# Hybrid linear and softmax attention block with product-key expert layer

A Trainium2 kernel in Tile, and a series of changes to it. Each change is traced through the code, then its result is given.

The kernel walks the 1056 rows in the groups of `GROUPS`: `inproj` normalises and projects a group, `attention` mixes linear and softmax heads, and `outproj` picks experts with `top16` and `select`. Rows of the tiles in `DENSE` go through `scatter`, which builds gate matrices with one-hot matmuls and stores them in `gsd`; `dense` then runs every expert over these rows, with operands split into high and low `F32R` parts. The remaining tiles go through `gather`, which fetches expert rows by indirect DMA and combines them on VectorE. Buffers come from tagged pools with a fixed number of slots, and the pools of `mctx` and of `dense` are opened separately. The framework orders reads and writes by tracking every tile access, and a slot is written again only after all accessors of the earlier tile are done.

## The inputs

The reference program's inputs, by name, type and shape:

~~~text
x_prompt: float32 [1, 1024, 1024]
x_sample: float32 [8, 4, 1024]
cache_kv_win: float32 [1, 8, 256, 2, 8, 64]
state_gla: float32 [1, 8, 4, 32, 64]
state_ret: float32 [1, 8, 4, 32, 64]
w_in: float32 [1, 1024, 3088]
w_gate2: float32 [1, 16, 128]
b_gate: float32 [1, 128]
g_gla: float32 [1, 64]
w_out: float32 [1, 1024, 1024]
g_mix: float32 [1, 1024]
g_ffn: float32 [1, 1024]
w_pq: float32 [1, 1024, 2048]
sub_keys: float32 [1, 2, 128, 128]
u_tab: float32 [1, 16384, 1024]
v_tab: float32 [1, 16384, 1024]
g_final: float32 [1024]
~~~

## The kernel

This version passes the check below. Parts that the changes do not touch are left out, as marked.

~~~python
import math
from contextlib import ExitStack
import numpy as np
import concourse.bass as bass
import concourse.tile as tile
from concourse import mybir
F32 = mybir.dt.float32
F32R = mybir.dt.float32r
BF = mybir.dt.bfloat16
I32 = mybir.dt.int32
U32 = mybir.dt.uint32
U16 = mybir.dt.uint16
U8 = mybir.dt.uint8
AF = mybir.ActivationFunctionType
OP = mybir.AluOpType
AX = mybir.AxisListType
PSUM = bass.MemoryType.PSUM
DRAM = bass.MemoryType.DRAM
D = 1024
NP = 1024
NS = 32
NT = NP + NS
EPS = 1e-6
NEG = -1e30
NCAND = 80
GROUPS = [[0], [1, 2], [3, 4], [5, 8], [6, 7]]
ORD = "nkgbq"
ORD0 = "gkqbvo"
ATT0 = 100
DENSE = [2, 3, 4, 5]
TD = sum(32 if t == 8 else 128 for t in DENSE)
TB = 8
EG = 4
EC = 8
PSG = (6, 7)
ATB = 4
NBB = 3
WB = 3
GB = 6
LOW = 10**6
LIN = 2
RB = 4
UB = 3
AB = 1
SCP = -200
O1B = 4
STB = 2
SCB = 1
DP = 3000
DLY = 1
ATTP = 1000
def shape_consts():
    f = np.float32
    c = {}
    c["ident"] = np.eye(128, dtype=f)
    t = np.arange(128)
    tp, tt = t[:, None], t[None, :]
    L = np.zeros((128, 9, 128), f)
    L[:, 0] = tp <= tt
    pm = np.zeros((128, 7, 64), np.int32)
    for s in range(7):
        H = 1 << s
# ... lines 63 to 70 left out
    c["lmat"] = (L / 16.0).astype(f).reshape(128, 9 * 128)
    c["pmask"] = pm.reshape(128, 7 * 64)
    t4 = np.arange(32)
    a, b = t4[:, None], t4[None, :]
# ... lines 75 to 94 left out
    slopes = 2.0 ** (-np.arange(1, 9))
    def bias(dist):
        cnt = ((dist <= 128).astype(int) + ((dist <= 512) & (dist % 4 == 0))
               + ((dist <= 2048) & (dist % 16 == 0)))
        cnt = np.where(dist >= 0, cnt, 0)
        lc = np.where(cnt > 0, np.log(np.maximum(cnt, 1)), NEG)
        return np.stack([np.where(cnt > 0, -s * dist + lc, NEG) for s in slopes])
# ... lines 102 to 124 left out
def build(tc, I, O):
    nc = tc.nc
    ctx = ExitStack()
    V, S, G, PE, SP = nc.vector, nc.scalar, nc.gpsimd, nc.tensor, nc.sync
    mctx = ExitStack()
    con = ctx.enter_context(tc.tile_pool(name="con", bufs=1))
    dr = ctx.enter_context(tc.tile_pool(name="dr", bufs=1, space=DRAM))
    gat = ctx.enter_context(tc.tile_pool(name="gat", bufs=1))
    t4p = {k: mctx.enter_context(tc.tile_pool(name="t_" + k, bufs=1)) for k in ("at", "kv", "nb")}
    big = mctx.enter_context(tc.tile_pool(name="big", bufs=1))
    wp = mctx.enter_context(tc.tile_pool(name="wp", bufs=1))
    t4p["na"] = mctx.enter_context(tc.tile_pool(name="t_na", bufs=1))
    mc = mctx.enter_context(tc.tile_pool(name="mc", bufs=1))
    t4p["st"] = mctx.enter_context(tc.tile_pool(name="t_st", bufs=1))
    sm = mctx.enter_context(tc.tile_pool(name="sm", bufs=1))
    t4p["tk"] = mctx.enter_context(tc.tile_pool(name="t_tk", bufs=1))
    ps = mctx.enter_context(tc.tile_pool(name="ps", bufs=1, space=PSUM))
    loads = []
    def cload(name, shape, src=None, pool=mc):
        x = pool.tile(shape, F32, name="c_" + name)
        loads.append(lambda: SP.dma_start(x, I[name] if src is None else src))
        return x
    def bcast(ap, n):
        return bass.AP(tensor=ap.tensor, offset=ap.offset, ap=[[0, 128], [1, n]])
    ident = cload("ident", [128, 128], pool=con)
    ggla = cload("g_gla", [128, 64], src=bcast(I["g_gla"], 64))
    lmat = cload("lmat", [128, 9 * 128])
    pmask = mc.tile([128, 7 * 64], U8, name="pmask")
    dmat = cload("dmat", [128, 512])
    gqk = cload("gqk", [128, 322])
    headsel = cload("headsel", [128, 4])
    bmask = cload("bmask", [32, 8])
    keysT = cload("keysT", [128, 256])
    wg2b = cload("wg2b", [17, 128])
    iota128 = cload("iota128", [128, 128], pool=con)
    iota16 = con.tile([128, 256], BF, name="iota16")
    iota16v = iota16.rearrange("p (a k) -> p a k", k=16)
    mhalf = con.tile([128, 4], F32, name="mhalf")
    V.memset(mhalf, -0.5)
    x1d = dr.tile([NT, D], F32, name="x1d")
    h2d = dr.tile([NT, D], F32, name="h2d")
    h2Td = dr.tile([128, 8, TD], F32, name="h2Td")
    gsd = dr.tile([TD // TB, 128, 128 * TB], F32, name="gsd")
    gbT = mc.tile([17, 256], F32, name="gbT")
    G.memset(gbT, 1.0)
    sbd = {}
    for nm in ("gla", "ret"):
        sbd[nm] = mc.tile([128, 256], F32, name="sbd_" + nm)
        G.memset(sbd[nm], 0.0)
    def pj():
        return ps.tile([128, 512], F32, name="pj", bufs=2)
    def tq():
        return ps.tile([128, 512], F32, name="tq", bufs=2)
    def sp_():
        return ps.tile([128, 512], F32, name="s", bufs=2)
    def scr_():
        return ps.tile([128, 512], F32, name="scr", bufs=1) if SCB == 1 else pj()
    def sct_():
        return ps.tile([128, 512], F32, name="sct", bufs=SCB)
    def t4(n, tag, bufs):
        x = t4p[tag].tile([128, 1024], F32, name=tag, bufs=bufs)
        return x[:, :n]
    def na(n=1024):
        return t4(n, "na", 4)
    def nb(n=1024):
        return t4(n, "nb", NBB)
    def ta(n=1024):
        return t4(n, "at", ATB)
    def tkv(n=1024):
        return t4(n, "kv", 3)
    def tt(n=1024):
        return t4(n, "tk", 3)
    def consts():
        for f in loads:
            f()
        x0 = nb(256)
        SP.dma_start(x0, I["iota16"])
        V.tensor_copy(iota16, x0)
        x0 = nb(448).bitcast(I32)
        SP.dma_start(x0, I["pmask"])
        V.tensor_copy(pmask, x0)
    def small(shape, dt=F32, name="sm", bufs=4):
        return sm.tile(shape, dt, name=name, bufs=bufs)
    def rstd_of(ss, n, nm):
        r = con.tile([128, 1], F32, name="rs" + nm, bufs=4)
        V.tensor_scalar(ss[:n], ss[:n], EPS, None, op0=OP.add)
        G.tensor_tensor(r[:n], ss[:n], mhalf[:n, :1], op=OP.pow)
        return r
    def rms(x, n, nm, junk):
        ss = con.tile([128, 1], F32, name="ss" + nm, bufs=4)
        S.activation(junk[:n], x, AF.Square, scale=1.0 / 32.0, accum_out=ss[:n])
        return rstd_of(ss, n, nm)
    def rows(t):
        return (NP, NS) if t == 8 else (t * 128, 128)
    def transpose_to(dst, c0, src, n):
        for half in range(2):
            p = pj()
            for k in range(4):
                kt = half * 4 + k
                sx = src[half][:n, k * 128:(k + 1) * 128] if isinstance(src, tuple) else src[:n, kt * 128:(kt + 1) * 128]
                PE.transpose(p[:, k * 128:k * 128 + n], sx, ident[:n, :n])
            S.activation(dst[:, half * 4:half * 4 + 4, c0:c0 + n],
                         p.rearrange("p (k t) -> p k t", t=128)[:, :, :n], AF.Copy)
    peer_q = []
    def f(x):
        return x.bitcast(F32)
# ... lines 231 to 234 left out
    def wtile(src):
        w = wp.tile([128, 1024], F32, name="w", bufs=WB)
        SP.dma_start(w, src)
        return w.rearrange("p (k m) -> p k m", k=8)
    def wn(src):
        r = []
        for q in range(2):
            w = wp.tile([128, 1024], F32, name="w", bufs=WB)
            SP.dma_start(w, src[:, q * 1024:(q + 1) * 1024])
            w = w.rearrange("p (k m) -> p k m", k=4)
            r += [w[:, k] for k in range(4)]
        return r
    class Grp:
        def __init__(self, tiles):
            self.tiles = tiles
            self.T = sum(rows(t)[1] for t in tiles)
            self.off, c = {}, 0
            for t in tiles:
                self.off[t] = c
                c += rows(t)[1]
            self.has_s = tiles[-1] == 8
            self.pt = [t for t in tiles if t < 8]
    def inproj(g):
        tiles, T, off, has_s, pt = g.tiles, g.T, g.off, g.has_s, g.pt
        TP = 128 * len(pt)
        hT = wp.tile([128, 8, T], F32, name="hT", bufs=2)
        gmix = na()
        for t in tiles:
            r0, n = rows(t)
            x = na()
            SP.dma_start(x[:n], I["x"][r0:r0 + n])
            if t == tiles[0]:
                SP.dma_start(gmix, bcast(I["g_mix"], D))
            if t == 0:
                consts()
            xn = na()
            rs = rms(x[:n], n, "a", xn)
            V.scalar_tensor_tensor(xn[:n], x[:n], rs[:n], gmix[:n], op0=OP.mult, op1=OP.mult)
            transpose_to(hT, off[t], xn, n)
        qT = big.tile([128, 4, T], F32, name="qT", bufs=2)
        qk = big.tile([128, 4, T], F32, name="qk", bufs=2)
        def proj(w, m, evac):
            p = pj()
            for kt in range(8):
                PE.matmul(p[:m, :T], w[:, kt, :m], hT[:, kt], start=kt == 0, stop=kt == 7)
            evac(p, 0, T)
        def ev_q(pr):
            def f(p, a, b):
                S.activation(qT[:, pr, a:b], p[:, :b - a], AF.Copy, scale=0.125)
            return f
        def ev_k(pr):
            def f(p, a, b):
                k = na(b - a)
                V.tensor_copy(k, p[:, :b - a])
                e = min(b, TP)
                c = pt[0] * 128 + a
                SP.dma_start(O["kT"][pr * 128:(pr + 1) * 128, c:c + e - a], k[:, :e - a])
                if b > TP:
                    SP.dma_start(O["kT"][pr * 128:(pr + 1) * 128, NP:], k[:, TP - a:])
            return f
        def ev_b(i):
            sc = 32 ** -0.5 if i % 2 == 0 else 1.0
            def f(p, a, b):
                S.activation(qk[:, i, a:b], p[:, :b - a], AF.Copy, scale=sc)
            return f
        def ev_g(p, a, b):
            V.tensor_copy(gbT[:16, a:b], p[:16, :b - a])
        nt = len(tiles)
        vv = big.tile([128, nt, 512], F32, name="vv", bufs=2)
        vb, vcc = vv[:, :, :256], vv[:, :, 256:]
        sil = big.tile([128, nt, 512], F32, name="sil", bufs=2)
        def nat(c):
            w = wn(I["w_nat"][c])
            for i, t in enumerate(tiles):
# ... lines 309 to 312 left out
                if c < 2:
                    vt = na(256)
                    S.activation(vt[:n], p[:n, :256], AF.Copy)
                    r0 = rows(t)[0]
                    SP.dma_start(O["v"][r0:r0 + n, c * 256:(c + 1) * 256], vt[:n])
                elif c in (2, 4):
                    S.activation((vb if c == 2 else vcc)[:n, i, :], p[:n, :256], AF.Copy)
                else:
                    th = na(256)
                    S.activation(th[:n], p[:n, :256], AF.Tanh, scale=0.5)
                    dst = sil[:n, i, (c // 2 - 1) * 256:(c // 2) * 256]
                    V.scalar_tensor_tensor(dst, th[:n], 1.0, p[:n, :256], op0=OP.add, op1=OP.mult)
        for x in (ORD0 if tiles[0] == 0 else ORD):
            if x in "nvo":
                for c in {"n": range(6), "v": range(2), "o": range(2, 6)}[x]:
                    nat(c)
            elif x == "g":
                wgb = na(128)
                SP.dma_start(wgb, I["w_gb"])
                proj(wgb.rearrange("p (k m) -> p k m", k=8), 16, ev_g)
            else:
                o, ev = {"k": (4, ev_k), "b": (8, ev_b), "q": (0, ev_q)}[x]
                for i in range(4):
                    proj(wtile(I["w_inT"][o + i]), 128, ev(i))
        g.__dict__.update(qT=qT, qk=qk, vb=vb, vcc=vcc, sil=sil, nt=nt)
        ls = g.ls = sm.tile([128, nt, 128], F32, name="ls", bufs=2)
        z = pj()
        for i, t in enumerate(tiles):
            n = rows(t)[1]
            PE.matmul(z[:n, i * 128:(i + 1) * 128], gbT[:, off[t]:off[t] + n], wg2b, start=True, stop=True)
        segs = ([(0, 128, 0, len(pt))] if pt else []) + ([(0, 32, nt - 1, nt)] if has_s else [])
        l1 = na(nt * 128).rearrange("p (k m) -> p k m", m=128)
        for a, n, i0, i1 in segs:
            zz = z.rearrange("p (k m) -> p k m", m=128)[:n, i0:i1]
            S.activation(l1[:n, i0:i1], zz, AF.Abs)
            S.activation(l1[:n, i0:i1], l1[:n, i0:i1], AF.Exp, scale=-1.0)
            S.activation(l1[:n, i0:i1], l1[:n, i0:i1], AF.Ln, bias=1.0)
            V.scalar_tensor_tensor(ls[:n, i0:i1], zz, 0.0, l1[:n, i0:i1], op0=OP.min, op1=OP.subtract)
    def attention(g):
        tiles, off, has_s, pt = g.tiles, g.off, g.has_s, g.pt
        qT, qk, vb, vcc, sil, nt, ls = g.qT, g.qk, g.vb, g.vcc, g.sil, g.nt, g.ls
        oa = g.oa = big.tile([128, nt, 512], F32, name="oa")
        def post(i, n, bps, cps, diag):
            pp = nb()
            ob, sq, oc = pp[:, :256], pp[:, 256:512], pp[:, 512:768]
            V.tensor_tensor(ob[:n].rearrange("p (h e) -> p h e", h=4),
                            vb[:n, i].rearrange("p (h e) -> p h e", h=4),
                            diag[:n, :, None].to_broadcast([n, 4, 64]), op=OP.mult)
            V.tensor_tensor(ob[:n], ob[:n], bps, op=OP.add)
            S.activation(sq[:n], ob[:n], AF.Square, scale=0.125)
            ms = small([128, 4], name="ms")
            V.tensor_reduce(ms[:n], sq[:n].rearrange("p (h e) -> p h e", h=4), axis=AX.X, op=OP.add)
            V.tensor_scalar(ms[:n], ms[:n], EPS, 4.0, op0=OP.add, op1=OP.mult)
            G.tensor_tensor(ms[:n], ms[:n], mhalf[:n], op=OP.pow)
            V.tensor_tensor(sil[:n, i, :256].rearrange("p (h e) -> p h e", h=4),
                            sil[:n, i, :256].rearrange("p (h e) -> p h e", h=4),
                            ggla[:n, None, :].to_broadcast([n, 4, 64]), op=OP.mult)
# ... lines 370 to 384 left out
            V.tensor_tensor(sil[:n, i, 256:].rearrange("p (h e) -> p h e", h=4),
                            oc[:n].rearrange("p (h e) -> p h e", h=4),
                            mc[:n, :, None].to_broadcast([n, 4, 64]), op=OP.mult)
        def new_state(nm, kd, v, dec, tmp):
            p1 = tq()
            PE.transpose(p1[:, :128], kd, ident)
            kn = small([128, 128], name="kn", bufs=1)
            S.activation(kn, p1[:, :128], AF.Copy)
            p2 = tq()
            PE.matmul(p2[:, :256], kn, v, start=True, stop=True)
            V.tensor_tensor(tmp.rearrange("p (h e) -> p h e", h=4), p2[:, :256].rearrange("p (h e) -> p h e", h=4),
                            headsel[:, :, None].to_broadcast([128, 4, 64]), op=OP.mult)
            V.scalar_tensor_tensor(sbd[nm], sbd[nm], dec, tmp, op0=OP.mult, op1=OP.add)
        def linear(i, t):
            cs = slice(off[t], off[t] + 128)
            E = nb()
            for q in range(2):
                pe_ = sp_()
                PE.matmul(pe_, ls[:, i], lmat[:, q * 512:(q + 1) * 512], start=True, stop=True)
                S.activation(E[:, q * 512:(q + 1) * 512], pe_, AF.Exp)
            pe2 = sp_()
            PE.matmul(pe2[:, :128], ls[:, i], lmat[:, 1024:], start=True, stop=True)
            E3 = E.rearrange("p (l t) -> p l t", t=128)
            Xq, Xk = nb(), nb()
            S.activation(Xk[:, 896:], pe2[:, :128], AF.Exp)
            dec = small([128, 1], name="dec", bufs=1)
            V.tensor_copy(dec, E[:, 127:128])
            V.tensor_tensor(Xq.rearrange("p (l t) -> p l t", t=128), E3,
                            qk[:, 0, None, cs].to_broadcast([128, 8, 128]), op=OP.mult)
            V.tensor_tensor(Xk[:, :896].rearrange("p (l t) -> p l t", t=128), E3[:, 1:],
                            qk[:, 1, None, cs].to_broadcast([128, 7, 128]), op=OP.mult)
            V.tensor_tensor(Xk[:, 896:], Xk[:, 896:], qk[:, 1, cs], op=OP.mult)
            att = E[:, :512]
            G.memset(att, 0.0)
            yield
            for h in range(4):
                dst = sp_()
                hs = slice(32 * h, 32 * h + 32)
                for s in range(7):
                    Hh = 1 << s
                    rhs = Xq[hs, 128 * (1 + s):128 * (2 + s)].rearrange("p (n two h) -> p n two h", two=2, h=Hh)[:, :, 1]
                    PE.matmul(dst[:, s * 64:(s + 1) * 64].rearrange("p (n h) -> p n h", h=Hh),
                              Xk[hs, 128 * s:128 * (s + 1)], rhs, start=True, stop=True,
                              tile_position=(32 * h, 0))
                for s in range(7):
                    Hh = 1 << s
                    o = att[:, h * 128:(h + 1) * 128].rearrange("p (n two h) -> p n two h", two=2, h=Hh)[:, :, 1]
                    V.copy_predicated(o, pmask[:, s * 64:(s + 1) * 64].rearrange("p (n h) -> p n h", h=Hh),
                                      dst[:, s * 64:(s + 1) * 64].rearrange("p (n h) -> p n h", h=Hh))
            qkp = E[:, 768:896]
            V.tensor_tensor(qkp, qk[:, 0, cs], qk[:, 1, cs], op=OP.mult)
            yield
            dps = tq()
            PE.matmul(dps[:, :4], qkp, headsel, start=True, stop=True)
            diag = small([128, 4], name="diag", bufs=2)
            V.tensor_copy(diag, dps[:, :4])
            bo = tq()
            PE.matmul(bo[:, :256], Xq[:, :128], sbd["gla"], start=True, stop=False)
            for h in range(4):
                PE.matmul(bo[:, h * 64:(h + 1) * 64], att[:, h * 128:(h + 1) * 128], vb[:, i, h * 64:(h + 1) * 64],
                          start=False, stop=h == 3)
            new_state("gla", Xk[:, 7 * 128:], vb[:, i], dec, E[:, 512:768])
            ob1 = Xk[:, :256]
            S.activation(ob1, bo[:, :256], AF.Copy)
            yield
            rt = nb()
            attc, qd, kd = rt[:, :512], rt[:, 512:640], rt[:, 640:768]
            for h in range(4):
                dst = sp_()
                hs = slice(32 * h, 32 * h + 32)
                PE.matmul(dst[:, :128], qk[hs, 3, cs], qk[hs, 2, cs], start=True, stop=True, tile_position=(32 * h, 0))
                V.tensor_tensor(attc[:, h * 128:(h + 1) * 128], dst[:, :128], dmat[:, h * 128:(h + 1) * 128], op=OP.mult)
            V.tensor_tensor(qd, qk[:, 2, cs], gqk[:, :128], op=OP.mult)
            V.tensor_tensor(kd, qk[:, 3, cs], gqk[:, 128:256], op=OP.mult)
            yield
            co = tq()
            PE.matmul(co[:, :256], qd, sbd["ret"], start=True, stop=False)
            for h in range(4):
                PE.matmul(co[:, h * 64:(h + 1) * 64], attc[:, h * 128:(h + 1) * 128], vcc[:, i, h * 64:(h + 1) * 64],
                          start=False, stop=h == 3)
            new_state("ret", kd, vcc[:, i], gqk[:, 320:321], rt[:, 768:])
            post(i, 128, ob1, co[:, :256], diag)
            yield
        def softmax():
            for h in range(8):
                W = (pt[-1] + 1) * 128
                if h % 2 == 0:
# ... lines 472 to 474 left out
                    SP.dma_start(vp, O["v"][:W, h * 64:h * 64 + 128].rearrange("(k p) c -> p k c", p=128))
                bias = tkv()
                SP.dma_start(bias[:, 1024 - W:], I["bias_p"][h][:, 1024 - W:])
                hs = slice(64 * (h % 2), 64 * (h % 2) + 64)
                for i, t in enumerate(pt):
                    w = (t + 1) * 128
                    sb = ta(w)
                    nm = None
                    for a in range(0, w, 512):
                        b = min(a + 512, w)
                        sp = sp_()
                        PE.matmul(sp[:, :b - a], qT[hs, h // 2, off[t]:off[t] + 128], kp[hs, a:b], start=True, stop=True)
                        prev, nm = nm, small([128, 1], name="nm")
# ... lines 488 to 505 left out
        def seq():
            for i, t in enumerate(pt):
                yield from linear(i, t)
# ... lines 509 to 525 left out
    def outproj(g):
        tiles, T, off, oa, sil, nt = g.tiles, g.T, g.off, g.oa, g.sil, g.nt
        oT = wp.tile([128, 8, T], F32, name="hT", bufs=2)
# ... lines 529 to 545 left out
        h2T = wp.tile([128, 8, T], F32, name="hT", bufs=2)
# ... lines 547 to 559 left out
        for i, t in enumerate(tiles):
            tk[t] = (t4p["tk"].tile([128, 2, 8, 16], F32, name="tks", bufs=2), t4p["tk"].tile([128, 2, 8, 16], U16, name="tki", bufs=2))
        for m2 in range(8):
            qkT = wp.tile([128, 2, T], F32, name="qkT", bufs=2)
# ... lines 564 to 569 left out
            for i, t in enumerate(tiles):
                n = rows(t)[1]
                p = scr_()
                for m in range(2):
                    PE.matmul(p[:n, m * 128:(m + 1) * 128], qkT[:, m, off[t]:off[t] + n],
                              keysT[:, m * 128:(m + 1) * 128], start=True, stop=True)
                sc = small([128, 256], name="sc", bufs=2)
                S.activation(sc[:n], p[:n, :256], AF.Copy)
                ts, ti = tk[t]
                for m in range(2):
                    top16(sc[:n, m * 128:(m + 1) * 128], ts[:n, m, m2], ti[:n, m, m2], n, 128)
        for i, t in enumerate(tiles):
            eg = select(t, *tk[t])
            if t in DENSE:
                with tc.high_priority(-SCP):
                    scatter(t, *eg)
            else:
                peer_q.append((t,) + eg)
    def top16(src, vals, idx, n, w):
        tmp = small([128, 128], name="tmp16", bufs=1)
        V.max(vals[:, :8], src)
        V.match_replace(tmp[:n, :w], vals[:, :8], src, -3e38)
        V.max(vals[:, 8:], tmp[:n, :w])
        V.max_index(idx[:, :8], vals[:, :8], src)
        V.max_index(idx[:, 8:], vals[:, 8:], tmp[:n, :w])
    def select(t, ts, ti):
        n = rows(t)[1]
        cx = tt()
        cand = cx[:, :8 * NCAND].rearrange("p (h c) -> p h c", h=8)
        V.tensor_tensor(cand[:n, :, :16], ts[:n, 1], ts[:n, 0, :, 0:1].to_broadcast([n, 8, 16]), op=OP.add)
        V.tensor_tensor(cand[:n, :, 16:72].rearrange("p h (a b) -> p h a b", b=8),
                        ts[:n, 0, :, 1:8, None].to_broadcast([n, 8, 7, 8]),
                        ts[:n, 1, :, None, :8].to_broadcast([n, 8, 7, 8]), op=OP.add)
        V.tensor_tensor(cand[:n, :, 72:], ts[:n, 0, :, 8:], ts[:n, 1, :, 0:1].to_broadcast([n, 8, 8]), op=OP.add)
        top = cx[:, 640:768].rearrange("p (h k) -> p h k", k=16)
        scr = tt()
# ... lines 606 to 614 left out
        m1 = scr[:, 768:].rearrange("p (c k) -> p c k", c=2)
        ab = small([128, 2, 8, 16], BF, name="ab", bufs=1)
        ab2 = ab.rearrange("p c h k -> p c (h k)")
        V.tensor_scalar(m1[:n, 0], pf[:n, 0], 1.0, 0.0, op0=OP.subtract, op1=OP.max)
# ... lines 619 to 636 left out
        gate = con.tile([128, 8, 16], F32, name="gate%d" % (t in DENSE), bufs=2 if t in DENSE else 3)
# ... lines 638 to 644 left out
        ei = con.tile([128, 128], I32, name="ei", bufs=3)
        V.scalar_tensor_tensor(ei[:n], ij[:n, 0], 128.0, ij[:n, 1], op0=OP.mult, op1=OP.add)
        return ei, gate
    def sample_linear(qk, c0, ls, vb, vcc, post):
# ... lines 649 to 656 left out
        E = es[:, :128]
# ... lines 658 to 741 left out
        post(outs[0], outs[1], diag)
    def sample_attention(qT, c0, dst):
        kvs = ta(640)
        ksT, vs = kvs[:, :128].rearrange("p (q t) -> p q t", q=4), kvs[:32, 128:]
# ... lines 746 to 791 left out
        for half in range(2):
            pT = pTs[half]
            o = tq()
            for b4 in range(4):
                b = half * 4 + b4
                vc = tkv().rearrange("p (k c) -> p k c", k=2)
                SP.dma_start(vc, I["vcache"][b].rearrange("(k p) c -> p k c", p=128))
                rs = slice(32 * b4, 32 * b4 + 32)
                for k in range(2):
                    PE.matmul(o[rs], pT[:, k * 128 + 32 * b4:k * 128 + 32 * b4 + 32], vc[:, k], start=k == 0, stop=False,
                              tile_position=(0, 32 * b4))
                PE.matmul(o[rs], pT[:32, 256 + 32 * b4:256 + 32 * b4 + 32], vs, start=False, stop=True,
                          tile_position=(0, 32 * b4))
            om = ta(512)
            V.scalar_tensor_tensor(om, o, rd[half], hmask, op0=OP.mult, op1=OP.mult)
            o2.append(om)
        f = tq()
        for half in range(2):
            PE.matmul(f[:32], sel[:, 32 * half:32 * half + 32], o2[half], start=half == 0, stop=half == 1)
        S.activation(dst, f[:32], AF.Copy)
    def final(acc, n, r0, gfin, q, junk=None, sq=None):
        if junk is None and sq is V:
            ss = con.tile([128, 1], F32, name="ssv", bufs=2)
            V.scalar_tensor_tensor(gfin[:n], acc, 1.0 / 1024.0, acc, op0=OP.mult, op1=OP.mult, accum_out=ss[:n])
            rs = rstd_of(ss, n, "v")
        else:
            rs = rms(acc, n, "f" if q is SP else "g", gfin if junk is None else junk)
        if junk is None:
            q.dma_start(gfin, bcast(I["g_final"], D))
        out = acc if junk is not None else gfin[:n]
        V.scalar_tensor_tensor(out, acc, rs[:n], gfin[:n], op0=OP.mult, op1=OP.mult)
        q.dma_start(O["y"][r0:r0 + n], out)
    def gather(t, ei, gate):
        r0, n = rows(t)
        inps = t in PSG
        R = 128 // n
        ncol, idx, gt = 128 // R, ei, gate.rearrange("p h k -> p (h k)")
        def gtile():
            return gat.tile([128, D], F32, name="g", bufs=GB)
        def wide():
            return gps[0].tile([128, D], F32, name="gacc", bufs=1) if inps else gat.tile([128, D], F32, name="gacc", bufs=1)
        if R > 1:
            idx = con.tile([128, ncol], I32, name="eip")
            gp = con.tile([128, ncol], F32, name="gatep")
            for q in range(R):
                G.dma_start(idx[q * n:(q + 1) * n], ei[:n, q * ncol:(q + 1) * ncol])
                G.dma_start(gp[q * n:(q + 1) * n], gt[:n, q * ncol:(q + 1) * ncol])
            gt = gp
        h2 = wide()
        x = gtile() if inps else h2
        for q in range(R):
            G.dma_start(x[q * n:(q + 1) * n], h2d[r0:r0 + n])
        if inps:
            S.activation(h2, x, AF.Copy)
        pre = gat.tile([128, 128], F32, name="pre", bufs=1)
        for e in range(ncol):
            g = gtile()
            G.indirect_dma_start(out=g, out_offset=None, in_=I["u_tab"],
                                 in_offset=bass.IndirectOffsetOnAxis(ap=idx[:, e:e + 1], axis=0))
            V.scalar_tensor_tensor(g, g, 1.0, h2, op0=OP.mult, op1=OP.mult, accum_out=pre[:, e:e + 1])
        act = pre
        S.activation(act[:, :ncol], pre[:, :ncol], AF.Gelu)
        V.tensor_tensor(act[:, :ncol], act[:, :ncol], gt, op=OP.mult)
        acc = wide()
        if R > 1:
            G.memset(acc, 0.0)
        x = gtile() if inps else acc
        G.dma_start(x[:n], x1d[r0:r0 + n])
        if inps:
            S.activation(acc, x, AF.Copy)
        for e in range(ncol):
            g = gtile()
            G.indirect_dma_start(out=g, out_offset=None, in_=I["v_tab"],
                                 in_offset=bass.IndirectOffsetOnAxis(ap=idx[:, e:e + 1], axis=0))
            V.scalar_tensor_tensor(acc, g, act[:, e:e + 1], acc, op0=OP.mult, op1=OP.add)
        for q in range(1, R):
            g = gtile()
            G.dma_start(g[:n], acc[q * n:(q + 1) * n])
            V.tensor_tensor(acc[:n], acc[:n], g[:n], op=OP.add)
        final(acc[:n], n, r0, gtile(), G, sq=None if inps else V)
    def scatter(t, gfl, gate):
        n = rows(t)[1]
        p = sct_()
        for q in range(2):
            PE.transpose(p[:, q * 128:q * 128 + n], gfl[:n, q], ident[:n, :n])
        PE.transpose(p[:, 256:256 + n], gate[:n].rearrange("p h k -> p (h k)"), ident[:n, :n])
        tr = small([128, 4, 128], name="tr", bufs=1)
        S.activation(tr[:, :3, :n], p[:, :384].rearrange("p (q t) -> p q t", t=128)[:, :, :n], AF.Copy)
        S.activation(tr[:, 3, :n], p[:, 256:256 + n], AF.Copy, scale=-1.0)
        for b in range(0, n, TB):
            st = t4p["st"].tile([128, 128, TB], F32, name="st", bufs=STB)
            for q in range(0, TB, 4):
                p = sct_()
                c = b + q
                for k in range(4):
                    if k % 2 == 0:
                        o2 = small([128, 2, 128], name="o2", bufs=2)
                        V.tensor_tensor(o2, iota128[:, None, :].to_broadcast([128, 2, 128]),
                                                     tr[:, 1, c + k:c + k + 2, None].to_broadcast([128, 2, 128]),
                                                     op=OP.is_equal)
                    i1, gt, ng = (tr[:, x, c + k:c + k + 1] for x in (0, 2, 3))
                    o1 = small([128, 128], name="o1", bufs=O1B)
                    S.activation(o1, iota128, AF.Abs, scale=-1.0, bias=i1)
                    S.activation(o1, o1, AF.Relu, scale=ng, bias=gt)
                    PE.matmul(p[:, k * 128:(k + 1) * 128], o2[:, k % 2], o1, start=True, stop=True)
                S.activation(st[:, :, q:q + 4], p.rearrange("p (k i) -> p i k", k=4), AF.Copy)
            SP.dma_start(gsd[(doff[t] + b) // TB], st.rearrange("p i t -> p (i t)"))
    gps = []
    def dense():
        dp, da, dv, dga, do, dgb = (ctx.enter_context(tc.tile_pool(name="d%d" % k, bufs=1, reuse_waits="tile"))
                                    for k in range(6))
        dps = ctx.enter_context(tc.tile_pool(name="dps", bufs=1, space=PSUM, reuse_waits="tile"))
        gps.append(dps)
        hl = dp.tile([128, 8, TD], F32R, name="hl")
        hh = dp.tile([128, 8, TD], F32R, name="hh")
        def raw():
            return dp.tile([128, D], F32, name="raw", bufs=RB)
        def split(x, hi, lo, eng):
            S.activation(hi, x, AF.Copy)
            eng.tensor_tensor(lo, x, f(hi), op=OP.subtract)
        for kt in range(8):
            x = raw()[:, :TD]
            SP.dma_start(x, h2Td[:, kt])
            split(x, hh[:, kt], hl[:, kt], V)
        oT = do.tile([128, 8, TD], F32, name="oT")
        gt = []
        def up(e):
            if e % EC == 0:
                x = (dga, dgb)[e // EC % 2].tile([128, TD // TB, EC * TB], F32, name="Gt")
                SP.dma_start(x, gsd[:, :, e * TB:(e + EC) * TB].rearrange("b p c -> p b c"))
                gt[:] = [x]
            u, v = raw(), raw()
            SP.dma_start(u, I["uT"][e])
            uh = dp.tile([128, 8, 128], F32R, name="uh", bufs=UB)
            ul = dp.tile([128, 8, 128], F32R, name="ul", bufs=UB)
            split(u.rearrange("p (k i) -> p k i", k=8), uh, ul, G)
            SP.dma_start(v, I["v_tab"][e * 128:(e + 1) * 128])
            vh = dv.tile([128, D], F32R, name="vh", bufs=EG)
            vl = dv.tile([128, D], F32R, name="vl", bufs=EG)
            split(v, vh, vl, G)
            p = dps.tile([128, TD], F32, name="pre", bufs=3)
            for n, (w, x) in enumerate(((uh, hh), (uh, hl), (ul, hh))):
                for kt in range(8):
                    PE.matmul(p, w[:, kt], x[:, kt], start=kt + n == 0, stop=kt == 7 and n == 2)
            S.activation(p, p, AF.Gelu)
            j = e % EC
            av = p.rearrange("p (b t) -> p b t", t=TB)
            V.tensor_tensor(av, av, gt[0][:, :, j * TB:(j + 1) * TB], op=OP.mult)
            ah = da.tile([128, TD], F32R, name="ah", bufs=EG + AB)
            al = da.tile([128, TD], F32R, name="al", bufs=EG + AB)
            split(p, ah, al, V)
            return vh, vl, ah, al
        def down(first, grp):
            for dt in range(8):
                p = dps.tile([128, TD], F32, name="out", bufs=3)
                ds = slice(dt * 128, (dt + 1) * 128)
                for j, (vh, vl, ah, al) in enumerate(grp):
                    for n, (w, x) in enumerate(((vh, ah), (vh, al), (vl, ah))):
                        PE.matmul(p, w[:, ds], x, start=j + n == 0, stop=j == EG - 1 and n == 2)
                if first:
                    V.tensor_copy(oT[:, dt], p)
                else:
                    V.tensor_tensor(oT[:, dt], oT[:, dt], p, op=OP.add)
# ... lines 955 to 962 left out
        for t in DENSE:
# ... lines 964 to 967 left out
            for half in range(2):
                p = dps.tile([128, 512], F32, name="out", bufs=3)
# ... lines 970 to 998 left out
_OUTS = {"y": (NT, D), "kT": (512, NT), "v": (NT, 512), "st_gla": (128, 64), "st_ret": (128, 64),
# ... lines 1000 to 1002 left out
    def tiles_of(w, m):
        k, n = w.shape
        return c(w.reshape(8, 128, n // m, m).transpose(2, 1, 0, 3).reshape(n // m, 128, 8 * m))
# ... lines 1006 to 1030 left out
def kernel(**inputs):
    import concourse.bacc as bacc
    from concourse.bass_utils import run_bass_kernel_spmd
    arrays = _layout({k: np.asarray(v) for k, v in inputs.items()})
    nc = bacc.Bacc("TRN2", target_bir_lowering=False, num_devices=1)
    I = {k: nc.dram_tensor("in_" + k, v.shape, mybir.dt.from_np(v.dtype), kind="ExternalInput").ap()
         for k, v in arrays.items()}
    O = {k: nc.dram_tensor("out_" + k, s, F32, kind="ExternalOutput").ap() for k, s in _OUTS.items()}
    with tile.TileContext(nc, schedule_with_timeline_sim=True) as tc:
        build(tc, I, O)
    r = run_bass_kernel_spmd(nc, [{"in_" + k: v for k, v in arrays.items()}], core_ids=[0]).results[0]
    return _results(r)
def _results(r):
    g = {k: r["out_" + k] for k in _OUTS}
    k_all = g["kT"].T.reshape(NT, 8, 64)
    v_all = g["v"].reshape(NT, 8, 64)
    kv = np.stack([k_all, v_all], 1)
    st = lambda s: s.reshape(1, 1, 4, 32, 64)
    sts = lambda s: s.reshape(4, 32, 8, 64).transpose(2, 0, 1, 3)[None]
    return (g["y"][:NP].reshape(1, NP, D), g["y"][NP:].reshape(8, 4, D),
            kv[:NP].reshape(1, 1, NP, 2, 8, 64), kv[NP:].reshape(1, 8, 4, 2, 8, 64),
            st(g["st_gla"]), sts(g["sts_gla"]), st(g["st_ret"]), sts(g["sts_ret"]))
~~~

## The check

Each version is built for the chip and then run in the instruction-level simulator with its race detector on. The run must end, and the outputs must be finite and agree with the reference within bounds. A version can fail by a data race (a PSUM bank conflict among them), a semaphore race, a deadlock, NaN or inf, wrong values, a read of memory that it has not written, or a refusal by the build. The simulator fills memory that was never written with NaN and refuses most reads of bytes that still belong to an earlier tile. Tile gives a tile its slot at its first write; tiles of one tag take their slots in the order in which the code first writes them, while other ready work may be reordered; a deadlock over slots is found when the kernel is built.

## Change 1, to the kernel above

~~~diff
--- before.py
+++ after.py
@@ -39,6 +39,7 @@
 GB = 6
 LOW = 10**6
 LIN = 2
+GTB = 2
 RB = 4
 UB = 3
 AB = 1
@@ -156,8 +157,8 @@
     bmask = cload("bmask", [32, 8])
     keysT = cload("keysT", [128, 256])
     wg2b = cload("wg2b", [17, 128])
-    iota128 = cload("iota128", [128, 128], pool=con)
-    iota16 = con.tile([128, 256], BF, name="iota16")
+    iota128 = cload("iota128", [128, 128])
+    iota16 = mc.tile([128, 256], BF, name="iota16")
     iota16v = iota16.rearrange("p (a k) -> p a k", k=16)
     mhalf = con.tile([128, 4], F32, name="mhalf")
     V.memset(mhalf, -0.5)
@@ -868,7 +869,7 @@
             g = gtile()
             G.dma_start(g[:n], acc[q * n:(q + 1) * n])
             V.tensor_tensor(acc[:n], acc[:n], g[:n], op=OP.add)
-        final(acc[:n], n, r0, gtile(), G, sq=None if inps else V)
+        final(acc[:n], n, r0, gtile(), G)
     def scatter(t, gfl, gate):
         n = rows(t)[1]
         p = sct_()
@@ -898,8 +899,8 @@
             SP.dma_start(gsd[(doff[t] + b) // TB], st.rearrange("p i t -> p (i t)"))
     gps = []
     def dense():
-        dp, da, dv, dga, do, dgb = (ctx.enter_context(tc.tile_pool(name="d%d" % k, bufs=1, reuse_waits="tile"))
-                                    for k in range(6))
+        dp, da, dg, dv, do = (ctx.enter_context(tc.tile_pool(name="d%d" % k, bufs=1, reuse_waits="tile"))
+                              for k in range(5))
         dps = ctx.enter_context(tc.tile_pool(name="dps", bufs=1, space=PSUM, reuse_waits="tile"))
         gps.append(dps)
         hl = dp.tile([128, 8, TD], F32R, name="hl")
@@ -917,7 +918,7 @@
         gt = []
         def up(e):
             if e % EC == 0:
-                x = (dga, dgb)[e // EC % 2].tile([128, TD // TB, EC * TB], F32, name="Gt")
+                x = dg.tile([128, TD // TB, EC * TB], F32, name="Gt", bufs=GTB)
                 SP.dma_start(x, gsd[:, :, e * TB:(e + EC) * TB].rearrange("b p c -> p b c"))
                 gt[:] = [x]
             u, v = raw(), raw()
~~~

The change moves `iota128` and `iota16` from `con` to `mc`, replaces pools `dga` and `dgb` with one `dg` holding `Gt` in `GTB = 2` slots, and has `gather` compute its final norm through `rms`. Two things are to be checked: whether every reader of `iota128` and `iota16` finishes before dense tiles reuse their bytes, and whether each `Gt` slot is refilled only after its `up` readers finish.

`iota128` and `iota16` now lie in `mc`, entered on `mctx`, while the pools of `dense` are entered on `ctx` with `reuse_waits="tile"`. A tile's release depends on all its accessors, and a tile over the same bytes is written only after it. In `scatter`, `iota128` feeds `OP.is_equal` on VectorE and `AF.Abs` on ScalarE. `dp`, `da`, `dg`, `dv` and `do` are locals of `dense`, so `select` and `scatter` take no slot from them, and neither does `gather` of tiles 0, 1 and 8, two of whose three `gate0` slots `select` of 6 and 7 waits for; data runs forward, through `gsd` into `Gt`. The readers finish first, and no circle arises.

`Gt` is 64 × 64 × 4 bytes, so two slots take 32 KiB, the size of `dga` plus `dgb`. The load at `e` = 8k serves the eight multiplies from 8k to 8k + 7, because `gt[:] = [x]` replaces it at 8k + 8. Its slot is written again at 8k + 16, after those eight readers, none of which needs the new load.

The norm's Square uses scale 1/32, which sums to the mean over 1024, and the `g_final` load follows it as a write after a write on `gfin`.

Verdict: it passes the check.

Result: the version passed the check.

## Change 2, on top of change 1

~~~diff
--- before.py
+++ after.py
@@ -23,28 +23,29 @@
 EPS = 1e-6
 NEG = -1e30
 NCAND = 80
-GROUPS = [[0], [1, 2], [3, 4], [5, 8], [6, 7]]
+GROUPS = [[0], [1, 2], [3, 8], [4, 5], [6, 7]]
 ORD = "nkgbq"
 ORD0 = "gkqbvo"
 ATT0 = 100
 DENSE = [2, 3, 4, 5]
 TD = sum(32 if t == 8 else 128 for t in DENSE)
-TB = 8
+TB = 16
 EG = 4
 EC = 8
 PSG = (6, 7)
 ATB = 4
 NBB = 3
 WB = 3
-GB = 6
+GB = 4
 LOW = 10**6
 LIN = 2
 GTB = 2
 RB = 4
-UB = 3
+UB = 2
 AB = 1
 SCP = -200
-O1B = 4
+DV4 = 1
+O1B = 3
 STB = 2
 SCB = 1
 DP = 3000
@@ -166,8 +167,6 @@
     h2d = dr.tile([NT, D], F32, name="h2d")
     h2Td = dr.tile([128, 8, TD], F32, name="h2Td")
     gsd = dr.tile([TD // TB, 128, 128 * TB], F32, name="gsd")
-    gbT = mc.tile([17, 256], F32, name="gbT")
-    G.memset(gbT, 1.0)
     sbd = {}
     for nm in ("gla", "ret"):
         sbd[nm] = mc.tile([128, 256], F32, name="sbd_" + nm)
@@ -274,6 +273,8 @@
             transpose_to(hT, off[t], xn, n)
         qT = big.tile([128, 4, T], F32, name="qT", bufs=2)
         qk = big.tile([128, 4, T], F32, name="qk", bufs=2)
+        gbT = big.tile([17, T], F32, name="gbT")
+        G.memset(gbT, 1.0)
         def proj(w, m, evac):
             p = pj()
             for kt in range(8):
@@ -335,7 +336,7 @@
                 o, ev = {"k": (4, ev_k), "b": (8, ev_b), "q": (0, ev_q)}[x]
                 for i in range(4):
                     proj(wtile(I["w_inT"][o + i]), 128, ev(i))
-        g.__dict__.update(qT=qT, qk=qk, vb=vb, vcc=vcc, sil=sil, nt=nt)
+        g.__dict__.update(qT=qT, qk=qk, gbT=gbT, vb=vb, vcc=vcc, sil=sil, nt=nt)
         ls = g.ls = sm.tile([128, nt, 128], F32, name="ls", bufs=2)
         z = pj()
         for i, t in enumerate(tiles):
@@ -810,13 +811,8 @@
         for half in range(2):
             PE.matmul(f[:32], sel[:, 32 * half:32 * half + 32], o2[half], start=half == 0, stop=half == 1)
         S.activation(dst, f[:32], AF.Copy)
-    def final(acc, n, r0, gfin, q, junk=None, sq=None):
-        if junk is None and sq is V:
-            ss = con.tile([128, 1], F32, name="ssv", bufs=2)
-            V.scalar_tensor_tensor(gfin[:n], acc, 1.0 / 1024.0, acc, op0=OP.mult, op1=OP.mult, accum_out=ss[:n])
-            rs = rstd_of(ss, n, "v")
-        else:
-            rs = rms(acc, n, "f" if q is SP else "g", gfin if junk is None else junk)
+    def final(acc, n, r0, gfin, q, junk=None):
+        rs = rms(acc, n, "f" if q is SP else "g", gfin if junk is None else junk)
         if junk is None:
             q.dma_start(gfin, bcast(I["g_final"], D))
         out = acc if junk is not None else gfin[:n]
@@ -892,8 +888,11 @@
                                                      op=OP.is_equal)
                     i1, gt, ng = (tr[:, x, c + k:c + k + 1] for x in (0, 2, 3))
                     o1 = small([128, 128], name="o1", bufs=O1B)
-                    S.activation(o1, iota128, AF.Abs, scale=-1.0, bias=i1)
-                    S.activation(o1, o1, AF.Relu, scale=ng, bias=gt)
+                    if k < DV4:
+                        V.tensor_scalar(o1, iota128, i1, gt, op0=OP.is_equal, op1=OP.mult)
+                    else:
+                        S.activation(o1, iota128, AF.Abs, scale=-1.0, bias=i1)
+                        S.activation(o1, o1, AF.Relu, scale=ng, bias=gt)
                     PE.matmul(p[:, k * 128:(k + 1) * 128], o2[:, k % 2], o1, start=True, stop=True)
                 S.activation(st[:, :, q:q + 4], p.rearrange("p (k i) -> p i k", k=4), AF.Copy)
             SP.dma_start(gsd[(doff[t] + b) // TB], st.rearrange("p i t -> p (i t)"))
~~~

The change regroups tiles 3, 4, 5 and 8, doubles `TB`, shrinks several rings, allocates `gbT` per group in `big`, builds some `o1` tiles on VectorE and always norms through `rms`. Two things are to be checked: whether each group's `gbT` keeps ones in row 16 and gets its single slot in time, and whether `scatter`'s 16-column `gsd` blocks match what `up` and `av` read.

`gbT` is `big.tile([17, T], F32, name="gbT")` in one slot, at most 256 columns or 1 KiB. `G.memset(gbT, 1.0)` fills all 17 rows, and `ev_g` then overwrites only `gbT[:16, a:b]`, a tracked write after write, so row 16 keeps its ones over all T columns, the 160 of `[3, 8]` included. The `z` matmuls of the same `inproj` read it. The next group's memset waits for them, and besides `gbT` they need only `wg2b` and a `pj` slot, nothing of a later group.

With `TB` = 16, `gsd` has 32 blocks of [128, 2048]. In `scatter`, `q` = 0, 4, 8 and 12 fill the 16 columns of `st`, and its flattening puts row i, token t at 16i + t. `up` loads columns 16e to 16e + 127, and slice `j` = `e % EC` covers 16j to 16j + 15. `av` splits 512 tokens into 32 blocks of 16, so every index agrees.

An `o1` from `OP.is_equal` and `OP.mult` holds `gt` at `i1` and zero elsewhere. The two `st` slots gain 8 KiB, which two fewer `g` slots return. Each `g`, `uh`, `ul` and `o1` is freed by reads that stand in the code before the next tile of its tag, so the shorter rings hold.

Verdict: it passes the check.

Result: the version passed the check.

## Change 3, to the kernel above

~~~diff
--- before.py
+++ after.py
@@ -417,20 +417,25 @@
             att = E[:, :512]
             G.memset(att, 0.0)
             yield
-            for h in range(4):
+            att4 = att.rearrange("p (h t) -> p h t", h=4)
+            for s0 in range(0, 7, 2):
                 dst = sp_()
-                hs = slice(32 * h, 32 * h + 32)
-                for s in range(7):
+                ss = range(s0, min(s0 + 2, 7))
+                for s in ss:
                     Hh = 1 << s
-                    rhs = Xq[hs, 128 * (1 + s):128 * (2 + s)].rearrange("p (n two h) -> p n two h", two=2, h=Hh)[:, :, 1]
-                    PE.matmul(dst[:, s * 64:(s + 1) * 64].rearrange("p (n h) -> p n h", h=Hh),
-                              Xk[hs, 128 * s:128 * (s + 1)], rhs, start=True, stop=True,
-                              tile_position=(32 * h, 0))
-                for s in range(7):
+                    for h in range(4):
+                        hs = slice(32 * h, 32 * h + 32)
+                        c = (s - s0) * 256 + h * 64
+                        rhs = Xq[hs, 128 * (1 + s):128 * (2 + s)].rearrange("p (n two h) -> p n two h", two=2, h=Hh)[:, :, 1]
+                        PE.matmul(dst[:, c:c + 64].rearrange("p (n h) -> p n h", h=Hh),
+                                  Xk[hs, 128 * s:128 * (s + 1)], rhs, start=True, stop=True,
+                                  tile_position=(32 * h, 0))
+                for s in ss:
                     Hh = 1 << s
-                    o = att[:, h * 128:(h + 1) * 128].rearrange("p (n two h) -> p n two h", two=2, h=Hh)[:, :, 1]
-                    V.copy_predicated(o, pmask[:, s * 64:(s + 1) * 64].rearrange("p (n h) -> p n h", h=Hh),
-                                      dst[:, s * 64:(s + 1) * 64].rearrange("p (n h) -> p n h", h=Hh))
+                    o = att4.rearrange("p k (n two h) -> p k n two h", two=2, h=Hh)[:, :, :, 1]
+                    m = pmask[:, s * 64:(s + 1) * 64].rearrange("p (n h) -> p n h", h=Hh)
+                    d = dst[:, (s - s0) * 256:(s - s0) * 256 + 256].rearrange("p (k n h) -> p k n h", k=4, h=Hh)
+                    V.copy_predicated(o, m[:, None].to_broadcast([128, 4, 64 // Hh, Hh]), d)
             qkp = E[:, 768:896]
             V.tensor_tensor(qkp, qk[:, 0, cs], qk[:, 1, cs], op=OP.mult)
             yield
@@ -449,11 +454,12 @@
             yield
             rt = nb()
             attc, qd, kd = rt[:, :512], rt[:, 512:640], rt[:, 640:768]
+            dst = sp_()
             for h in range(4):
-                dst = sp_()
                 hs = slice(32 * h, 32 * h + 32)
-                PE.matmul(dst[:, :128], qk[hs, 3, cs], qk[hs, 2, cs], start=True, stop=True, tile_position=(32 * h, 0))
-                V.tensor_tensor(attc[:, h * 128:(h + 1) * 128], dst[:, :128], dmat[:, h * 128:(h + 1) * 128], op=OP.mult)
+                PE.matmul(dst[:, h * 128:(h + 1) * 128], qk[hs, 3, cs], qk[hs, 2, cs], start=True, stop=True,
+                          tile_position=(32 * h, 0))
+            V.tensor_tensor(attc, dst, dmat, op=OP.mult)
             V.tensor_tensor(qd, qk[:, 2, cs], gqk[:, :128], op=OP.mult)
             V.tensor_tensor(kd, qk[:, 3, cs], gqk[:, 128:256], op=OP.mult)
             yield
~~~

The change makes `linear` fill each `dst` with all four heads, two levels of `s` at a time, merge them with one `V.copy_predicated` per level, and form `attc` with one multiply. Two things are to be checked: whether matmuls at four row positions of `tile_position` may write one `dst` bank without an intervening wait, and whether `o`, `m` and `d` address matching elements for every `Hh`.

`dst = sp_()` is a [128, 512] F32 tile, 2 KiB per partition, one PSUM bank. At `s` = 0 the loop over `h` issues matmuls into columns 0:64, 64:128, 128:192 and 192:256 of it, with `tile_position` rows 0, 32, 64 and 96, and each output spans all 128 partitions. No other engine touches `dst` between `h` = 0 and `h` = 1: the first `V.copy_predicated` follows all eight matmuls. So the second matmul has no wait on the first.

The Trainium skill's page "TensorE: Matmul & The Clock Gate" says that matmuls on different row tiles run concurrently, starting about 4 ns apart. Its page "PSUM — Partial Sum Buffer" says that two row tiles of one tiling mode writing one bank and quadrant collide, with error 1004 from four fp32 columns. Here each writes 64, so `h` = 1 races `h` = 0, on a chip too.

`o`, `m` and `d` do agree: all are [128, 4, 64 // Hh, Hh], and `d` starts where `c` does. The shared `dst` of `attc` repeats the fault, but two `yield`s later, so the level loop is met first.

Verdict: it fails with a data race.

Result: the version failed with a data race.

~~~text
PsumBankConflict: PSUM bank conflict (core 0): PE WRITE(s_523) and the earlier PE WRITE(s_523) both use PSUM bank 3, partitions 0-31, and nothing orders them: the earlier instruction is PE instruction #174 and engine PE is only synchronized with PE instructions through #172. PSUM collision: two Tensor Engine matmuls from different row tiles (stationary operands at SBUF partitions 0 and 32, tiling mode 32x128) write the same PSUM bank quadrant (partitions 0-127 and 0-127) without ordering. The PE array runs different row tiles of one tiling mode concurrently; on trn2 this is NRT error 1004 (PSUM_COLLISION) at 4 or more fp32 columns per matmul and silently wrong sums at 1-2 columns. Order the two with a semaphore wait, or put them on different banks. (neuron-cc's scheduler fences such pairs, in a pass concourse does not run; Tile serializes the accesses to each PSUM bank.)
[cut]
~~~
